# A change to a kernel

A Trainium2 kernel in Tile. Each change is traced through the code before it is run; then its result is given, and at the end why.

## The inputs

From the reference program:

~~~python
D_MODEL = 1024
BATCH = 1
SEQ = 256
DEPTH = 2
HEAD_DIM = 64
MOBA_HEADS = 8
SB_HEADS = 8
MOBA_WIDTH = MOBA_HEADS * HEAD_DIM
SB_WIDTH = SB_HEADS * HEAD_DIM
ATTN_IN = 3 * (MOBA_WIDTH + SB_WIDTH)
ATTN_OUT = MOBA_WIDTH + SB_WIDTH
MOBA_BLOCK = 256
MOBA_TOPK = 3
MOBA_Q_CHUNK = 32
SB_Q_BLOCK = 128
ROPE_THETA = 500000.0
ROPE_DIMS = HEAD_DIM // 4
GDN_HEADS = 8
GDN_HEAD_DIM = 128
GDN_WIDTH = GDN_HEADS * GDN_HEAD_DIM
GDN_IN = 4 * GDN_WIDTH + 2 * GDN_HEADS
GDN_CONV = 4
GDN_CHUNK = 64
FFN_HIDDEN = -(-8 * D_MODEL // (3 * 256)) * 256
N_EVEN = (DEPTH + 1) // 2
N_ODD = DEPTH // 2
EPS = 1e-6
CTX_LEN = 256
GRID_W = 64
D_FF = 2816
N_MOD = 9
D_MIX = 1024
F_GROUPS = 4
F_GROUP_DIM = 64
F_W = F_GROUPS * F_GROUP_DIM
CONV_HEADS = 4
CONV_HEAD_DIM = 64
CONV_W = CONV_HEADS * CONV_HEAD_DIM
CONV_K = 3
MLA_HEADS = 8
QK_NOPE = 64
QK_ROPE = 32
V_DIM = 64
Q_LORA = 384
KV_LORA = 256
MLA_OUT = MLA_HEADS * V_DIM
ROPE_BASE = 10000.0
AXIS_ROPE = QK_ROPE // 2
Q_BLOCK = 128
def setup_inputs(seed=0):
    out = dict(first_inputs(seed))
    for name, value in second_inputs(seed + 1).items():
        if name != "x":
            out[name + "_2"] = value
    return out
def setup_inputs(seed=0):
    import zlib
    import numpy as np
    out = dict(_drawn_inputs(seed))
    spreads = {}
    factors = {'norm_mix_g': 2.749,
     'gdn_norm_g': 4.95,
     'ctx_2': 3.817,
     'ffn1_norm_2': 8.0,
     'mix_norm_2': 5.676,
     'q_norm_2': 38.927,
     'kv_norm_2': 41.057,
     'ffn2_norm_2': 42.153,
     'final_norm_2': 8.129}
    for name, (base, spread) in spreads.items():
        noise = np.random.default_rng([zlib.crc32(name.encode()), seed]).standard_normal(out[name].shape)
        drawn = base * np.exp(spread * noise) if base else spread * noise
        out[name] = jnp.asarray(drawn.astype(out[name].dtype))
    for name, factor in factors.items():
        out[name] = (out[name] * factor).astype(out[name].dtype)
    return out
~~~

## The kernel

This version passes the check below. Parts that the changes do not touch are left out, as marked.

~~~python
import math
from contextlib import ExitStack
import numpy as np
import concourse.bass as bass
import concourse.tile as tile
from concourse import mybir
F32 = mybir.dt.float32
F32R = mybir.dt.float32r
I32 = mybir.dt.int32
AF = mybir.ActivationFunctionType
OP = mybir.AluOpType
AX = mybir.AxisListType
T = 256
D = 1024
KT = D // 128
FT = 2816 // 128
EPS = 1e-6
MODS_IN, MODS_OUT = 6, 10
THIRDS = [(0, 8), (8, 15), (15, 22)]
UNIT = 1024
NEG = -1.0e30
LOG_SET = "natural_log_exp_and_others"
SILU_SET = "silu_and_others"
ATTN_SCALE = 96.0 ** -0.5
def _mods(name, l, ch):
    return [("mod", (name, l, ch, kt), [(name, l, kt * 128, ch * 1024, 1024)]) for kt in range(KT)]
def _cols(key, name, l, c0, w=128, kts=KT):
    return ("mat", key, [(name, l, kt * 128, c0, w) for kt in range(kts)])
def _rows(key, name, l, m, k0, k1):
    return ("mat", key, [(name, l, k * 128, m * 128, 128) for k in range(k0, k1)])
def _spread(units, mods, every):
    out, mods = mods[:3], mods[3:]
    for i, u in enumerate(units):
        out.append(u)
        if i % every == every - 1 and mods:
            out.append(mods.pop(0))
    return out + mods
def _evenly(units, mods, a, b):
    n = len(units) - a - b
    out, k = [], 0
    for i, u in enumerate(units):
        out.append(u)
        while k < len(mods) and i >= a + k * n // len(mods):
            out.append(mods[k])
            k += 1
    return out
def _ffn_units(key, win, wout, l):
    u = []
    for t, (j0, j1) in enumerate(THIRDS):
        for j in range(j0, j1):
            u.append(_cols((key, "g", j), win, l, j * 128))
            u.append(_cols((key, "u", j), win, l, 2816 + j * 128))
        for m in range(KT):
            u.append(_rows((key, "o", t, m), wout, l, m, j0, j1))
    return u
# ... lines 56 to 69 left out
def plan():
    def A(l, *chs):
        return sum([_mods("ada_w", l, c) for c in chs], [])
    def B(l, *chs):
        return sum([_mods("w_mod_2", l, c) for c in chs], [])
# ... lines 75 to 98 left out
    u += _evenly(_ffn_units(("f", 1), "ffn_w_in", "ffn_w_out", 1), B(0, 1, 2), MODS_IN, MODS_OUT)
    u += _evenly(_ffn_units(("f1", 0), "ffn1_w_in_2", "ffn1_w_out_2", 0), B(0, 3, 4, 5, 6, 7), MODS_IN, MODS_OUT)
    u += _spread(_mix_units(0), B(0, 8), 2)
    u += _evenly(_ffn_units(("f2", 0), "ffn2_w_in_2", "ffn2_w_out_2", 0), B(1, 0, 1, 2, 3), MODS_IN, MODS_OUT)
    u += _evenly(_ffn_units(("f1", 1), "ffn1_w_in_2", "ffn1_w_out_2", 1), B(1, 4, 5, 6, 7), MODS_IN, MODS_OUT)
    u += _spread(_mix_units(1), B(1, 8), 2)
    u += _ffn_units(("f2", 1), "ffn2_w_in_2", "ffn2_w_out_2", 1)
    return u
PLAN = plan()
WIDTH = [sum(b[4] for b in x[2]) for x in PLAN]
OFFS = np.concatenate([[0], np.cumsum([w * 128 for w in WIDTH])]).tolist()
WTOTAL = OFFS[-1]
def pack_weights(inp):
# ... lines 112 to 117 left out
    arr["w_kr"] = np.tile(inp["w_in_2"][:, :, 1664:1696], (1, 1, 4))
# ... lines 119 to 128 left out
    for (kind, key, blocks), w, o in zip(PLAN, WIDTH, OFFS):
        v = out[o:o + 128 * w].reshape(128, w)
        c = 0
        for name, l, r0, c0, cw in blocks:
            a = arr[name] if l is None else arr[name][l]
            v[:, c:c + cw] = a[r0:r0 + 128, c0:c0 + cw]
            c += cw
    return out
def _vec(v):
    return np.ascontiguousarray(v.reshape(-1, 128).T)
COLS = {}
def _col_plan():
    o = 0
    for name, n in (("norm_mix_g", 16), ("norm_ffn_g", 16), ("ada_b", 96), ("final_norm_g", 8),
                    ("gdn_conv", 96), ("gdn_norm_g", 1), ("a_log", 1), ("dt", 1), ("c", 8),
                    ("b_mod_2", 144), ("ffn1_norm_2", 16), ("mix_norm_2", 16), ("ffn2_norm_2", 16),
                    ("final_norm_2", 8), ("conv_w_2", 12), ("q_norm_2", 6), ("kv_norm_2", 4),
                    ("c_2", 8), ("c_ctx_2", 8), ("inv_freq", 1)):
        COLS[name] = (o, n)
        o += n
    return o
NCOL = _col_plan()
def pack_cols(i):
    def pad(v):
        p = np.zeros((128, 1), np.float32)
        p[:v.size, 0] = v
        return p
    def lay(v):
        return np.concatenate([_vec(v[l]) for l in range(v.shape[0])], axis=1)
# ... lines 158 to 162 left out
    parts = {
        "norm_mix_g": lay(i["norm_mix_g"]), "norm_ffn_g": lay(i["norm_ffn_g"]), "ada_b": lay(i["ada_b"]),
        "final_norm_g": _vec(i["final_norm_g"]), "gdn_conv": conv1, "gdn_norm_g": _vec(i["gdn_norm_g"][0]),
        "a_log": pad(i["gdn_a_log"][0]), "dt": pad(i["gdn_dt_bias"][0]), "c": _vec(i["c"][0]),
        "b_mod_2": lay(i["b_mod_2"]), "ffn1_norm_2": lay(i["ffn1_norm_2"]), "mix_norm_2": lay(i["mix_norm_2"]),
        "ffn2_norm_2": lay(i["ffn2_norm_2"]), "final_norm_2": _vec(i["final_norm_2"]), "conv_w_2": conv2,
        "q_norm_2": lay(i["q_norm_2"]), "kv_norm_2": lay(i["kv_norm_2"]), "c_2": _vec(i["c_2"][0]),
# ... lines 170 to 172 left out
def constants():
# ... lines 174 to 188 left out
    st = np.where(p[:, None] < p[None, :], 0.0, NEG)
# ... lines 190 to 219 left out
    for g in range(2):
        s = slice(64 * g, 64 * g + 64)
        dd[s, 64 * g:64 * g + 64] = np.cos(ad) / 128.0
        dd[s, 128 + 64 * g:128 + 64 * g + 64] = np.sin(ad) / 128.0
# ... lines 224 to 229 left out
    c["rope2"] = np.concatenate([np.tile(np.cos(ang), (4, 1)), np.tile(np.sin(ang), (4, 1))], 1)
    return {k: np.ascontiguousarray(v.astype(np.float32)) for k, v in c.items()}
CONST = constants()
CONST_GROUPS = (("ident", "ones", "triu"),
# ... lines 234 to 236 left out
    def __init__(self, hi, lo):
        self.hi, self.lo = hi, lo
PHASES = {
    "attn": {"h": (512, 8), "qz": (512, 6), "v": (512, 4), "u": (256, 4), "og": (512, 8), "pz": (768, 3),
             "sm": (512, 2), "e": (768, 1), "pt": (768, 1), "tab": (512, 1), "t": (256, 2)},
    "ffn1": {"h": (512, 8), "t": (256, 4), "s": (256, 3), "hid": (512, 11), "macc": (1024, 2)},
    "ffn2": {"h": (512, 16), "t": (256, 4), "s": (512, 2), "hid": (512, 18), "macc": (1024, 2)},
    "gdn": {"h": (512, 8), "t": (256, 2), "qk": (512, 5), "v": (256, 5), "at": (384, 4), "lt": (384, 4),
            "vb": (256, 4), "dec": (384, 2), "kb": (256, 1), "m": (512, 2), "dt": (512, 3), "d": (512, 2),
            "y": (512, 2), "uu": (512, 2), "os": (512, 4), "ga": (256, 3)},
    "mix": {"h": (512, 18), "t": (256, 2), "raw": (512, 6), "tmp": (512, 4), "o": (512, 8), "p": (512, 2),
            "pt": (512, 2), "ru": (256, 1)},
}
LEAD = 2
TAIL = 3
class Builder:
    RAW, RAWM, SPL = 6, 3, 5
    LOOK, LOOKS = 12, 3
    def __init__(self, tc, es, a):
        self.tc, self.nc, self.a = tc, tc.nc, a
        def pool(name, bufs=1, **k):
            return es.enter_context(tc.tile_pool(name=name, bufs=bufs, **k))
        self.cp = pool("const")
        self.xp = pool("x")
        self.rp = pool("raw", self.RAW)
        self.rm = pool("rawm", self.RAWM)
        self.sp = pool("spl", self.SPL)
        self.np_ = pool("norm")
        self.sm = pool("small", 4)
        self.pp = pool("psum", space=bass.MemoryType.PSUM)
        self.pos = self.pd = self.ps = 0
        self.raw, self.spl = {}, {}
        self.mod = {}
        self.unsettled = None
        self.nt = 0
        self.pes = None
    def phase(self, name):
        if self.pes is not None:
            self.pes.close()
        self.pes = ExitStack()
        if name:
            self.tags = PHASES[name]
            self.wp = self.pes.enter_context(self.tc.tile_pool(name=name, bufs=1, reuse_waits="tile"))
    def t(self, tag, n=None, dt=F32):
        self.nt += 1
        c, b = self.tags[tag]
        return self.wp.tile([128, n or c], dt, name=f"{tag}_{self.nt}", tag=tag, bufs=b)
    def col(self, n):
        self.nt += 1
        return self.sm.tile([128, n], F32, name=f"s{self.nt}", tag="s")
    def keep(self, n, name):
        return self.cp.tile([128, n], F32, name=name)
    def nrm(self, tag, n, bufs):
        self.nt += 1
        return self.np_.tile([128, n], F32, name=f"{tag}_{self.nt}", tag=tag, bufs=bufs)
    def psum(self, tag, bufs):
        self.nt += 1
        return self.pp.tile([128, 512], F32, name=f"p{tag}_{self.nt}", tag=tag, bufs=bufs)
    def mm(self):
        return self.psum("mm", 3)
    def ax(self):
        return self.psum("ax", 3)
    def pump(self):
        nc = self.nc
        while self.pd < min(len(PLAN), self.pos + self.LOOK):
            kind, n, i = PLAN[self.pd][0], WIDTH[self.pd], self.pd
            p, tag = (self.rm, "rawm") if kind == "mod" else (self.rp, "raw")
            t = p.tile([128, UNIT], F32, name=f"r{i}", tag=tag)
            nc.sync.dma_start(t[:, :n], self.a["w"][OFFS[i]:OFFS[i] + 128 * n].rearrange("(p c) -> p c", p=128))
            self.raw[i] = t
            self.pd += 1
        ahead, i = 0, self.pos
        while i < self.pd and ahead < self.LOOKS:
            if PLAN[i][0] == "mat":
                ahead += 1
                if i >= self.ps:
                    n = WIDTH[i]
                    r = self.raw.pop(i)
                    h = self.sp.tile([128, UNIT], F32R, name=f"h{i}", tag="wh")
                    lo = self.sp.tile([128, UNIT], F32R, name=f"l{i}", tag="wl")
                    nc.scalar.copy(h[:, :n], r[:, :n])
                    nc.vector.tensor_tensor(lo[:, :n], r[:, :n], h[:, :n].bitcast(F32), op=OP.subtract)
                    self.spl[i] = Unit(h, lo)
                    self.ps = i + 1
            i += 1
    def get(self, key):
        self.flush()
        i = self.pos
        assert PLAN[i][1] == key, (PLAN[i][1], key)
        self.pump()
        self.pos += 1
        return self.spl.pop(i)
    def flush(self):
        while self.pos < len(PLAN) and PLAN[self.pos][0] == "mod":
            self.pump()
            r = self.raw.pop(self.pos)
            self.mod_unit(PLAN[self.pos][1], r)
            self.pos += 1
    def mm3(self, out, u, j, ah, al, start, stop, w=128):
        nc = self.nc
        wh, wl = u.hi[:, j * w:j * w + w], u.lo[:, j * w:j * w + w]
        nc.tensor.matmul(out, wh, ah, start=start, stop=False)
        nc.tensor.matmul(out, wh, al, start=False, stop=False)
        nc.tensor.matmul(out, wl, ah, start=False, stop=stop)
    def mmt(self, out, ah, al, u, j, start, stop, w=512):
        nc = self.nc
        wh, wl = u.hi[:, j * w:j * w + w], u.lo[:, j * w:j * w + w]
        nc.tensor.matmul(out, ah, wh, start=start, stop=False)
        nc.tensor.matmul(out, ah, wl, start=False, stop=False)
        nc.tensor.matmul(out, al, wh, start=False, stop=stop)
    def gemm(self, u, h, c0, c1, p=None):
        p = self.mm()[:, :c1 - c0] if p is None else p
        k = len(h)
        for j, (ah, al) in enumerate(h):
            self.mm3(p, u, j, ah[:, c0:c1], al[:, c0:c1], j == 0, j == k - 1)
        return p
    def lead(self, units, h, c0, c1):
        ps = [(self.ax if i % 2 else self.mm)()[:, :c1 - c0] for i in range(len(units))]
        k = len(h)
        for j, (ah, al) in enumerate(h):
            for u, p in zip(units, ps):
                self.mm3(p, u, j, ah[:, c0:c1], al[:, c0:c1], j == 0, j == k - 1)
        return ps
    def pair(self, tag, n):
        if n <= T:
            t = self.t(tag, 512, F32R)
            return t[:, :n], t[:, T:T + n]
        return self.t(tag, 512, F32R)[:, :n], self.t(tag, 512, F32R)[:, :n]
    def split(self, src, hi, lo):
        self.nc.scalar.copy(hi, src)
        self.nc.vector.tensor_tensor(lo, src, hi.bitcast(F32), op=OP.subtract)
        return hi, lo
    def log_set(self):
        self.tc.keep_in_program_order(self.nc.scalar.preload_act_table_set(LOG_SET))
    def mod_unit(self, key, r):
        self.settle()
        name, l, ch, kt = key
        s0, ns = (0, 1) if name == "ada_w" else (1, 2)
        if kt == 0:
            self.acc_mod = "macc" in self.tags
            if self.acc_mod:
                self.macc = [self.t("macc") for _ in range(ns)]
            else:
                self.pmod = self.psum("md", 1)
        if not self.acc_mod:
            self.mod_rows(self.pmod, self.cond[:, kt, :], r, kt == 0, kt == KT - 1)
            if kt == KT - 1:
                self.mod_end(key, self.pmod)
            return
        for s, a in enumerate(self.macc):
            e = self.mod_engine(s, kt)
            w = self.cond[:, kt, s0 + s:s0 + s + 1]
            if kt == 0:
                e.tensor_scalar(a, r, w, None, op0=OP.mult)
            else:
                e.scalar_tensor_tensor(a, r, w, a, op0=OP.mult, op1=OP.add)
        if kt == KT - 1:
            self.unsettled = key, s0, self.macc
    def mod_engine(self, s, kt):
        return self.nc.vector
    def mod_rows(self, p, w, r, start, stop):
        for g in range(4):
            self.nc.tensor.matmul(p[32 * g:32 * g + 32, :256], w, r[:, 256 * g:256 * g + 256],
                                  start=start, stop=stop)
    def settle(self):
        if self.unsettled is not None:
            key, s0, acc = self.unsettled
            self.unsettled = None
            p = self.psum("md", 1)
            for s, a in enumerate(acc):
                self.mod_rows(p, self.pick[:, s0 + s, :], a, s == 0, s == len(acc) - 1)
            self.mod_end(key, p)
    def mod_end(self, key, p):
        nc = self.nc
        name, l, ch, _ = key
        e = self.sm.tile([128, 256], F32, name=f"me{name}{l}{ch}", tag="me", bufs=1)
# ... lines 413 to 416 left out
        v = q[:, :256].rearrange("p (h g q) -> p g h q", h=2, g=4)
        ns = 1 if name == "ada_w" else 2
        t = self.keep(8 * ns, f"mod_{name}_{l}_{ch}")
        o, _ = COLS["ada_b" if ns == 1 else "b_mod_2"]
        nch = 6 if ns == 1 else 9
        b = self.cols[:, o + (l * nch + ch) * 8:o + (l * nch + ch) * 8 + 8]
        for s in range(ns):
            nc.vector.tensor_tensor(t[:, 8 * s:8 * s + 8].rearrange("p (g h) -> p g h", h=2),
                                    v[:, :, :, s if ns == 1 else 1 + s],
                                    b.rearrange("p (g h) -> p g h", h=2), op=OP.add)
            if ns == 2 and ch in (2, 8):
                nc.vector.tensor_scalar(t[:, 8 * s:8 * s + 8], t[:, 8 * s:8 * s + 8], 0.5, None, op0=OP.mult)
        self.mod[name, l, ch] = t
    def gain(self, name, l, gname, ch):
        t = self.mod[name, l, ch]
        o = COLS[gname][0] + 8 * l
        ns = 1 if name == "ada_w" else 2
        r = self.keep(8 * ns, f"gain_{name}_{l}_{ch}")
        for s in range(ns):
            self.nc.vector.scalar_tensor_tensor(r[:, 8 * s:8 * s + 8], t[:, 8 * s:8 * s + 8], 1.0,
                                                self.cols[:, o:o + 8], op0=OP.add, op1=OP.mult)
        return r
    def rsq(self, ss, inv):
        nc = self.nc
        r, y, a = self.nrm("r", T, 3), self.nrm("y", T, 2), self.nrm("a", T, 2)
        nc.scalar.activation(y, ss, AF.Ln, scale=inv, bias=self.eps)
        nc.scalar.activation(y, y, AF.Exp, scale=-0.5)
        nc.vector.tensor_tensor(a, y, y, op=OP.mult)
        nc.vector.scalar_tensor_tensor(a, ss, EPS / inv, a, op0=OP.add, op1=OP.mult)
        nc.vector.tensor_scalar(a, a, -0.5 * inv, 1.5, op0=OP.mult, op1=OP.add)
        nc.vector.tensor_tensor(r, y, a, op=OP.mult)
        return r
    def stats(self, total=KT):
        return {"acc": None, "first": {}, "n": {}, "total": total, "p": {}}
    def push(self, st, src, c0, c1):
        nc, tot = self.nc, st["total"]
        s = self.nrm("sq", 512, 2)
        c = slice(c0, c1)
        nc.scalar.activation(s[:, c], src[:, c], AF.Square)
        for g in range(c0 // T, c1 // T):
            n = st["n"][g] = st["n"].get(g, 0) + 1
            if n == 1:
                st["first"][g] = s
        if 1 < n < tot:
            if st["acc"] is None:
                st["acc"] = self.nrm("acc", 512, 1)
            a = st["acc"][:, c]
            e = nc.gpsimd if n < tot - 1 else nc.vector
            e.tensor_tensor(a, st["first"][c0 // T][:, c] if n == 2 else a, s[:, c], op=OP.add)
        if n == tot:
            for g in range(c0 // T, c1 // T):
                p = st["p"][g] = (self.ax() if g else self.psum("nm", 1))[:, :T]
                cg = slice(g * T, g * T + T)
                if tot > 1:
                    a = st["acc"] if tot > 2 else st["first"][g]
                    nc.tensor.matmul(p, self.ones, a[:, cg], start=True, stop=False)
                nc.tensor.matmul(p, self.ones, s[:, cg], start=tot == 1, stop=True)
    def enter(self, st, ns, A, B, lead):
        nc = self.nc
        h = [self.pair("h", ns * T) for _ in range(KT)]
        for s in range(ns):
            c = slice(s * T, s * T + T)
            r = self.rsq(st["p"][s], 1.0 / D)
            for k in range(KT):
                t = self.t("t")
                a, b = A[:, 8 * s + k:8 * s + k + 1], B[:, 8 * s + k:8 * s + k + 1]
                nc.vector.scalar_tensor_tensor(t, self.x[k][:, c], a, r, op0=OP.mult, op1=OP.mult)
                nc.scalar.activation(h[k][0][:, c], t, AF.Identity, bias=b)
                nc.vector.scalar_tensor_tensor(h[k][1][:, c], t, b, h[k][0][:, c].bitcast(F32),
                                               op0=OP.add, op1=OP.subtract)
            lead(h, s)
        return h
    def resid(self, m, p, c0, c1, gate):
        for s in range(c0 // T, c1 // T):
            v = self.x[m][:, s * T:s * T + T]
            self.nc.vector.scalar_tensor_tensor(v, p[:, s * T - c0:s * T + T - c0],
                                                gate[:, 8 * s + m:8 * s + m + 1], v, op0=OP.mult, op1=OP.add)
    def project_out(self, units, src, ns, gate, st, tail=True):
        n = ns * T
        lead = KT - TAIL if ns > 1 and tail else KT
        for m in range(lead):
            p = self.gemm(self.get(units(m)), src, 0, n)
            self.resid(m, p, 0, n, gate())
            if st is not None:
                self.push(st, self.x[m], 0, n)
        if lead < KT:
            us = [self.get(units(m)) for m in range(lead, KT)]
            for s in range(ns):
                for m in range(lead, KT):
                    p = self.gemm(us[m - lead], src, s * T, s * T + T)
                    self.resid(m, p, s * T, s * T + T, gate())
                    self.push(st, self.x[m], s * T, s * T + T)
    def ffn(self, key, st, ns, A, B, gate, more):
        nc = self.nc
        n = ns * T
        hid, us = {}, {}
        def act(j, pg, pu, c0, c1):
            s = self.t("s", n if ns > 1 else T)
            nc.scalar.activation(s[:, :c1 - c0], pg, AF.Silu)
            nc.vector.tensor_tensor(s[:, :c1 - c0], s[:, :c1 - c0], pu, op=OP.mult)
            if j not in hid:
                hid[j] = self.pair("hid", n)
            self.split(s[:, :c1 - c0], hid[j][0][:, c0:c1], hid[j][1][:, c0:c1])
        def lead(h, s):
            if s == 0:
                for j in range(LEAD):
                    us[j] = (self.get((key, "g", j)), self.get((key, "u", j)))
            ps = self.lead([u for j in range(LEAD) for u in us[j]], h, s * T, s * T + T)
            for j in range(LEAD):
                pg, pu = ps[2 * j:2 * j + 2]
                c = (s * T, s * T + T)
                act(j, pg, pu, *c)
        h = self.enter(st, ns, A, B, lead)
        new = self.stats() if more else None
        for t, (j0, j1) in enumerate(THIRDS):
            for j in range(max(j0, LEAD), j1):
                pg = self.gemm(self.get((key, "g", j)), h, 0, n)
                pu = self.gemm(self.get((key, "u", j)), h, 0, n)
                act(j, pg, pu, 0, n)
            if t == 2:
                self.log_set()
            self.project_out(lambda m: (key, "o", t, m), [hid[j] for j in range(j0, j1)], ns, gate,
                             new if t == 2 else None, tail=t == 2)
        return new
    def rope_tables(self):
        nc = self.nc
        pi = self.sm.tile([128, T], I32, name="pos_i", tag="me", bufs=1)
        nc.scalar.dma_start(pi, bass.AP(tensor=self.a["pos"].tensor, offset=self.a["pos"].offset,
                                        ap=[[0, 128], [1, T]]))
        ang, kk, rr = self.t("u"), self.t("u"), self.t("u")
        nc.vector.tensor_copy(kk, pi)
        o = COLS["inv_freq"][0]
        nc.vector.tensor_scalar(ang, kk, self.cols[:, o:o + 1], None, op0=OP.mult)
        tab = self.t("tab")
        magic = 12582912.0
        c1, c2 = 6.28125, 0.0019350051879882812
        c3 = 2 * math.pi - c1 - c2
        for i, (sh, add) in enumerate(((0.25, math.pi / 2), (0.0, 0.0))):
            nc.vector.tensor_scalar(kk, ang, 1 / (2 * math.pi), sh, op0=OP.mult, op1=OP.add)
            nc.vector.tensor_scalar(kk, kk, magic, None, op0=OP.add)
            nc.vector.tensor_scalar(kk, kk, magic, None, op0=OP.subtract)
            nc.vector.scalar_tensor_tensor(rr, kk, -c1, ang, op0=OP.mult, op1=OP.add)
            nc.vector.scalar_tensor_tensor(rr, kk, -c2, rr, op0=OP.mult, op1=OP.add)
            nc.vector.scalar_tensor_tensor(rr, kk, -c3, rr, op0=OP.mult, op1=OP.add)
            if add:
                nc.vector.tensor_scalar(rr, rr, add, None, op0=OP.add)
            nc.vector.tensor_scalar(rr, rr, math.pi, -math.pi, op0=OP.min, op1=OP.max)
            nc.scalar.activation(tab[:, i * T:i * T + T], rr, AF.Sin)
        return tab[:, :T], tab[:, T:]
    def vproj(self, key, h):
        ps = [self.mm(), self.mm()]
        for g in range(4):
            u = self.get((key, g))
            for i in range(2):
                kt = 2 * g + i
                ah, al = h[kt]
                for tt in range(2):
                    s = slice(128 * tt, 128 * tt + 128)
                    self.mmt(ps[tt], ah[:, s], al[:, s], u, i, kt == 0, kt == KT - 1)
        out = []
        for tt in range(2):
# ... lines 578 to 581 left out
    def headsplit(self, src):
        z = self.t("qz")
        self.nc.scalar.activation(z[:, :T], src, AF.Copy, scale=self.c["half"][:, 0:1])
        self.nc.vector.tensor_scalar(z[:, T:], src, self.c["half"][:, 1:2], None, op0=OP.mult)
        return z
    def av(self, pt, v, hp):
        nc = self.nc
        o = self.ax()
        for a in range(2):
            r = o[64 * a:64 * a + 64, :]
            h = slice((2 * hp + a) * 64, (2 * hp + a) * 64 + 64)
            nc.tensor.matmul(r[:, 0:128], v[0][:, h], pt[:, a, 0:128], start=True, stop=True)
            nc.tensor.matmul(r[:, 128:256], v[0][:, h], pt[:, a, 128:256], start=True, stop=False)
            nc.tensor.matmul(r[:, 128:256], v[1][:, h], pt[:, a, 256:384], start=False, stop=True)
        return self.split(o[:, :T], *self.pair("og", T))
    def moba_proj(self, h):
        nc = self.nc
        cos, sin = self.rope
        qz, ks = [], []
        for m in range(4):
            pq = self.gemm(self.get(("qa", m)), h, 0, T)
            pk = self.gemm(self.get(("ka", m)), h, 0, T)
            for p, i in ((pq, 0), (pk, 1)):
# ... lines 605 to 610 left out
                if i:
                    kk = self.x[m][:, T:]
                    nc.vector.tensor_tensor(kk, t, u, op=OP.add)
                    ks.append(kk)
                else:
                    nc.vector.tensor_tensor(t, t, u, op=OP.add)
                    qz.append(self.headsplit(t))
        return qz, ks, self.vproj("va", h)
    def softmax_rows(self, s, na, scale, P):
        nc = self.nc
        mx, tot = self.col(na), self.col(na)
        nc.vector.tensor_reduce(mx, s, axis=AX.X, op=OP.max)
        nc.vector.tensor_scalar(mx, mx, -scale, None, op0=OP.mult)
        for a in range(na):
            nc.scalar.activation(P[:, a], s[:, a], AF.Exp, scale=scale, bias=mx[:, a:a + 1],
                                 accum_out=tot[:, a:a + 1])
        nc.vector.reciprocal(tot, tot)
        for a in range(na):
            nc.vector.tensor_scalar(P[:, a], P[:, a], tot[:, a:a + 1], None, op0=OP.mult)
    def moba_scores(self, qkv, hp):
        nc = self.nc
        qz, ks, v = qkv
        P = self.t("pz").rearrange("p (a k) -> p a k", a=2)
        for qt in range(2):
            n = 128 * (qt + 1)
            s = self.mm().rearrange("p (a k) -> p a k", a=2)[:, :, :n]
            for a in range(2):
                q0 = a * T + qt * 128
                nc.tensor.matmul(s[:, a], qz[hp][:, q0:q0 + 128], ks[hp][:, :n], start=True, stop=True)
            sm = self.t("sm").rearrange("p (a k) -> p a k", a=2)[:, :, :n]
            mask = self.c["m_causal"][:, T - n:]
            nc.vector.tensor_tensor(sm, s, mask[:, None, :].to_broadcast([128, 2, n]), op=OP.add)
            self.softmax_rows(sm, 2, 0.125, P[:, :, 128 * qt:128 * qt + n])
        return P
    def moba_values(self, qkv, hp, P):
        nc = self.nc
        pt = self.t("pt").rearrange("p (a k) -> p a k", a=2)
        for a in range(2):
            p = self.ax()
            for i in range(3):
                nc.tensor.transpose(p[:, i * 128:i * 128 + 128], P[:, a, i * 128:i * 128 + 128], self.ident)
            (nc.scalar.copy if a else nc.vector.tensor_copy)(pt[:, a], p[:, :384])
        return self.av(pt, qkv[2], hp)
    def sb_proj(self, h):
        nc = self.nc
        qz, ks = [], []
        for m in range(4):
            pq = self.gemm(self.get(("qb", m)), h, 0, T)
            pk = self.gemm(self.get(("kb", m)), h, 0, T)
            qz.append(self.headsplit(pq))
            kk = self.x[4 + m][:, T:]
            nc.scalar.copy(kk, pk)
            ks.append(kk)
        return qz, ks, self.vproj("vb", h)
    def sb_scores(self, qkv, hp):
# ... lines 666 to 668 left out
        for a in range(2):
# ... lines 670 to 672 left out
            nc.tensor.matmul(s[:, 256:384], ks[hp][:, 128:256], qz[hp][:, o + 128:o + 256], start=True, stop=True)
            nc.vector.scalar_tensor_tensor(z[:, a], s[:, :384], 0.125, self.c["m_sb"], op0=OP.mult, op1=OP.add)
        nc.scalar.activation(e, z, AF.Abs)
        nc.scalar.activation(e, e, AF.Exp, scale=-1.0)
        nc.scalar.activation(e, e, AF.Ln, bias=1.0)
        nc.vector.scalar_tensor_tensor(e, z, 0.0, e, op0=OP.max, op1=OP.add)
        return z, e
    def sb_weights(self, z, e):
        nc = self.nc
        tl = self.c["tril"]
        for a in range(2):
            c = self.ax()
            nc.tensor.matmul(c[:, 0:128], tl, e[:, a, 0:128], start=True, stop=True)
            nc.tensor.matmul(c[:, 128:256], tl, e[:, a, 128:256], start=True, stop=False)
            nc.tensor.matmul(c[:, 128:256], self.ones, e[:, a, 256:384], start=False, stop=True)
            nc.tensor.matmul(c[:, 256:384], tl, e[:, a, 256:384], start=True, stop=True)
            nc.vector.tensor_tensor(z[:, a], z[:, a], c[:, :384], op=OP.subtract)
        nc.scalar.activation(z, z, AF.Exp)
    def attention(self, st, A, B, gate):
        h = self.enter(st, 1, A, B, lambda h, s: None)
        qa = self.moba_proj(h)
        P, oa, ob, ze = {}, [], [], {}
# ... lines 695 to 700 left out
        for i in range(6):
# ... lines 702 to 705 left out
            if i > 1:
                ob.append(self.av(ze[i - 2][0], qb[2], i - 2))
        new = self.stats()
        for s, o in ((0, oa), (1, ob)):
            for m in range(0, 8, 2):
                u = self.get(("ao", s, m))
                for i in range(2):
                    p = self.mm()[:, :T]
                    for j in range(4):
                        self.mm3(p, u, 4 * i + j, o[j][0], o[j][1], j == 0, j == 3)
                    self.resid(m + i, p, 0, T, gate())
                    if s:
                        self.push(new, self.x[m + i], 0, T)
# ... lines 719 to 749 left out
    def conv4(self, y, p, i):
        nc = self.nc
        o = COLS["gdn_conv"][0] + 4 * i
        w = [self.cols[:, o + j:o + j + 1] for j in range(4)]
        nc.vector.tensor_scalar(y, p, w[3], None, op0=OP.mult)
        for sft in (1, 2, 3):
            nc.vector.scalar_tensor_tensor(y[:, sft:], p[:, :T - sft], w[3 - sft], y[:, sft:],
                                           op0=OP.mult, op1=OP.add)
# ... lines 758 to 776 left out
    def bcol(self, i):
        return self.gb[:, i:i + 1].to_broadcast([128, 128])
# ... lines 779 to 781 left out
        at, lt = self.t("at"), self.t("lt")
# ... lines 783 to 814 left out
    def gdn_inverse(self, lts):
        nc = self.nc
        lev = self.c["m_lev"]
        def masked(n, pair):
            m = self.t("m")
            mv = m.rearrange("p (h b t) -> p h b t", h=2, b=2)
            for a in range(2):
                nc.gpsimd.tensor_tensor(mv[:, a], pair[a].rearrange("p (b t) -> p b t", b=3)[:, 0::2, :],
                                        lev[:, None, n * 128:n * 128 + 128].to_broadcast([128, 2, 128]), op=OP.mult)
            return m
        def tr(src):
            p = self.ax()
            for i in range(4):
                nc.tensor.transpose(p[:, i * 128:i * 128 + 128], src[:, i * 128:i * 128 + 128], self.ident)
            t = self.t("d")
            nc.scalar.copy(t, p)
            return t
        def prod(a, b):
            p = self.ax()
            for i in range(4):
                s = slice(i * 128, i * 128 + 128)
                nc.tensor.matmul(p[:, s], a[:, s], b[:, s], start=True, stop=True)
            return p
        G = range(len(lts))
# ... lines 839 to 862 left out
    def gdn_chain(self, heads, qkv):
        nc = self.nc
        mats = [self.gdn_mats(hd, *t) for hd, t in zip(heads, qkv)]
        G = range(len(heads) // 2)
# ... lines 867 to 907 left out
        return out
    def gdn(self, st, A, B, gate):
        nc = self.nc
        h = self.enter(st, 1, A, B, lambda h, s: None)
# ... lines 912 to 920 left out
        new = self.stats()
# ... lines 922 to 933 left out
    def mix(self, l, st, A, B, gate, ns):
        nc, c = self.nc, self.c
        no = T * ns
        raw, us = {}, {}
        first = (("kv", l, 0), ("kv", l, 1), ("kr", l), ("ql", l, 0))
        def put(key, p, c0, c1):
            if key not in raw:
                raw[key] = self.t("raw")
            nc.scalar.copy(raw[key][:, c0:c1], p)
        def lead(h, s):
            if s == 0:
                for key in first:
                    us[key] = self.get(key)
            for key in first:
                if key[0] != "ql" or s < ns:
                    cc = (s * T, s * T + T)
                    put(key, self.gemm(us[key], h, *cc), *cc)
        def normed(tiles, gname, cols):
            o = COLS[gname][0] + len(tiles) * l
            for s in range(cols // T):
                cc = slice(s * T, s * T + T)
                st = self.stats(len(tiles))
                for t in tiles:
                    self.push(st, t, s * T, s * T + T)
                r = self.rsq(st["p"][s], 1.0 / (128 * len(tiles)))
                for j, t in enumerate(tiles):
                    nc.vector.scalar_tensor_tensor(t[:, cc], t[:, cc], self.cols[:, o + j:o + j + 1], r,
                                                   op0=OP.mult, op1=OP.mult)
# ... lines 962 to 970 left out
        o = self.fourier(l, h, ns) + self.conv(l, h, ns)
        kv = [self.split(t, *self.pair("h", 512)) for t in kv]
        u = self.get(("uv", l))
        V = []
        for tt in range(4):
            ps = self.mm()
            s = slice(128 * tt, 128 * tt + 128)
            for kt in range(2):
                self.mmt(ps, kv[kt][0][:, s], kv[kt][1][:, s], u, kt, kt == 0, kt == 1)
# ... lines 980 to 982 left out
        K = []
        for p in range(4):
# ... lines 985 to 992 left out
            K += [a, b]
        ql = [self.split(t[:, :no], *self.pair("h", no)) for t in ql]
        for p in range(4):
            u = self.get(("uq", l, p))
            Q = []
            for i in range(2):
# ... lines 999 to 1002 left out
                nc.scalar.copy(q[:, :no], ps[:, :no])
                self.rope2(q, slice(64, 96) if i == 0 else slice(0, 32))
                Q.append(q)
            out = self.t("o")
            for s in range(ns):
                self.attend(Q, K[2 * p:2 * p + 2], V, p, s * T, 512 if s == 0 else 256, out)
            o.append(out)
        src = [self.split(t[:, :no], *self.pair("h", no)) for t in o]
        new = self.stats()
        self.project_out(lambda m: ("mo", l, m), src, ns, gate, new)
        return new
    def fourier(self, l, h, ns):
        nc, c = self.nc, self.c
        no = T * ns
        us, out = [], []
        for j in range(2):
            p = self.gemm(self.get(("f", l, j)), h, 0, no)
            t = self.t("tmp")
            nc.scalar.copy(t[:, :no], p)
            us.append(t)
            out.append(self.t("o"))
        for s in range(ns):
            P = []
            for nt in range(2):
                ps = self.ax()
                for j in range(2):
                    a = s * T + nt * 128
                    nc.tensor.matmul(ps[:, 256 * j:256 * j + 256], us[j][:, a:a + 128], c["dft_d"],
                                     start=True, stop=True)
                P.append(self.t("tmp"))
                nc.scalar.copy(P[nt], ps)
            for j in range(2):
                ps = self.ax()
                for i in range(4):
                    nt, cs = divmod(i, 2)
                    nc.tensor.matmul(ps[:, :T], P[nt][:, 256 * j + 128 * cs:256 * j + 128 * cs + 128],
                                     c["dft_n"][:, 512 * nt + 256 * cs:512 * nt + 256 * cs + 256],
                                     start=i == 0, stop=i == 3)
                nc.vector.tensor_copy(out[j][:, s * T:s * T + T], ps[:, :T])
        return out
    def conv(self, l, h, ns):
# ... lines 1044 to 1050 left out
        for j in range(2):
# ... lines 1052 to 1059 left out
            nc.vector.scalar_tensor_tensor(yv[:, :, 1:], gv[:, :, :T - 1], w[0], yv[:, :, 1:],
                                           op0=OP.mult, op1=OP.add)
            nc.vector.scalar_tensor_tensor(yv[:, :, :T - 1], gv[:, :, 1:], w[2], yv[:, :, :T - 1],
                                           op0=OP.mult, op1=OP.add)
            out.append(y)
        for j in range(2):
# ... lines 1066 to 1068 left out
    def rope2(self, t, rows):
        nc = self.nc
        ps = self.ax()
        nc.tensor.matmul(ps[:, :T], self.c["rot2"], t[:, :T], start=True, stop=True)
        u = self.t("ru")
        tab = self.c["rope2"]
        nc.vector.tensor_tensor(u[rows], ps[rows, :T], tab[rows, T:], op=OP.mult)
        nc.vector.tensor_tensor(t[rows, :T], t[rows, :T], tab[rows, :T], op=OP.mult)
        nc.vector.tensor_tensor(t[rows, :T], t[rows, :T], u[rows], op=OP.add)
    def attend(self, Q, K, V, hp, t0, nk, out):
        nc = self.nc
# ... lines 1080 to 1082 left out
        for a in range(2):
            hd = slice(64 * (2 * hp + a), 64 * (2 * hp + a) + 64)
            for qt in range(2):
                q = slice(t0 + 128 * qt, t0 + 128 * qt + 128)
                s = self.mm()
                nc.tensor.matmul(s[:, :nk], Q[a][:, q], K[a][:, k0:], start=True, stop=True)
                P = self.t("p")
# ... lines 1090 to 1099 left out
    def load_consts(self, i, tag):
        names = CONST_GROUPS[i]
        n = sum(CONST[x].shape[1] for x in names)
        t = self.cp.tile([128, n], F32, name=f"const{i}", tag=tag)
        self.nc.scalar.dma_start(t, self.a[f"const{i}"])
        o, c = 0, {}
        for x in names:
            c[x] = t[:, o:o + CONST[x].shape[1]]
            o += CONST[x].shape[1]
        return c
    def scaled(self, st, gname):
        r = self.rsq(st["p"][0], 1.0 / D)
        o = COLS[gname][0]
        for k in range(KT):
            v = self.x[k][:, :T]
            self.nc.vector.scalar_tensor_tensor(v, v, self.cols[:, o + k:o + k + 1], r, op0=OP.mult, op1=OP.mult)
            yield k, v
    def build(self):
        nc, a = self.nc, self.a
        self.cols = self.keep(NCOL, "cols")
        nc.scalar.dma_start(self.cols, a["cols"])
        self.x = []
        for k in range(KT):
            t = self.xp.tile([128, 512], F32, name=f"x{k}")
            nc.scalar.dma_start(t[:, :T], a["xT"][:, k])
            self.x.append(t)
        g0 = self.load_consts(0, "cst0")
        self.ident, self.ones, self.triu = g0["ident"], g0["ones"], g0["triu"]
        self.c = self.load_consts(1, "cst1")
        self.eps = self.keep(1, "eps")
        nc.vector.memset(self.eps, EPS)
        cond = self.cp.tile([128, KT, 32], F32, name="cond")
        self.cond = cond
        nc.gpsimd.memset(cond, 0.0)
        self.pick = self.cp.tile([128, 3, 32], F32, name="pick")
        nc.gpsimd.memset(self.pick, 0.0)
        for i, n in enumerate(("c", "c_2", "c_ctx_2")):
            nc.gpsimd.memset(self.pick[:, i, i:i + 1], 1.0)
            o = COLS[n][0]
            nc.scalar.activation(cond[:, :, i], self.cols[:, o:o + 8], AF.Silu)
        self.phase("attn")
        self.rope = self.rope_tables()
        self.log_set()
        st = self.stats()
        for k in range(KT):
            self.push(st, self.x[k], 0, T)
        def mods(name, l, i, gname):
            self.flush()
            self.settle()
            return self.gain(name, l, gname, i + 1), self.mod[name, l, i], lambda: self.mod[name, l, i + 2]
        for l in range(2):
            if l:
                self.phase("gdn")
            A, B, gate = mods("ada_w", l, 0, "norm_mix_g")
            st = (self.gdn if l else self.attention)(st, A, B, gate)
            self.dump(f"x{2 * l}")
            self.phase("ffn1")
            A, B, gate = mods("ada_w", l, 3, "norm_ffn_g")
            st = self.ffn(("f", l), st, 1, A, B, gate, True)
            self.dump(f"x{2 * l + 1}")
        new = self.stats()
        for k in range(KT):
            nc.scalar.dma_start(self.x[k][:, T:], a["ctxT"][:, k])
            self.push(new, self.x[k], T, 512)
        for k, v in self.scaled(st, "final_norm_g"):
            self.push(new, self.x[k], 0, T)
        self.dump("x3")
        self.c = self.load_consts(2, "cst1")
        st = new
        w = "w_mod_2"
        for l in range(2):
            last = l == 1
            self.phase("ffn2")
            A, B, gate = mods(w, l, 0, "ffn1_norm_2")
            st = self.ffn(("f1", l), st, 2, A, B, gate, True)
            self.dump(f"y{l}a")
            self.phase("mix")
            A, B, gate = mods(w, l, 3, "mix_norm_2")
            st = self.mix(l, st, A, B, gate, 1 if last else 2)
            self.dump(f"y{l}b")
            self.phase("ffn1" if last else "ffn2")
            A, B, gate = mods(w, l, 6, "ffn2_norm_2")
            st = self.ffn(("f2", l), st, 1 if last else 2, A, B, gate, True)
            self.dump(f"y{l}c")
        for k, v in self.scaled(st, "final_norm_2"):
            (nc.sync if k % 2 else nc.scalar).dma_start(a["out"][:, k], v)
        self.phase(None)
        assert self.pos == len(PLAN)
    def dump(self, name):
        pass
def body(tc, a):
    with ExitStack() as es:
        Builder(tc, es, a).build()
def arrays(inputs):
    inp = {k: np.asarray(v) for k, v in inputs.items()}
    r = {"w": pack_weights(inp), "cols": pack_cols(inp), "pos": np.ascontiguousarray(inp["positions"]).reshape(1, T)}
    for n, k in (("xT", "x"), ("ctxT", "ctx_2")):
        r[n] = np.ascontiguousarray(inp[k][0].T.reshape(KT, 128, T).transpose(1, 0, 2))
    for i, names in enumerate(CONST_GROUPS):
        r[f"const{i}"] = np.ascontiguousarray(np.concatenate([CONST[x] for x in names], axis=1))
    return r
def kernel(**inputs):
    import concourse.bacc as _bacc
    import concourse.tile as _tile
    from concourse import mybir as _mybir
    from concourse.bass_utils import run_bass_kernel_spmd as _run
    nc = _bacc.Bacc("TRN2", target_bir_lowering=False, num_devices=1)
    data = arrays(inputs)
    a = {}
    for name, v in data.items():
        a[name] = nc.dram_tensor(name, v.shape, _mybir.dt.from_np(v.dtype), kind="ExternalInput").ap()
    a["out"] = nc.dram_tensor("out", (128, KT, T), F32, kind="ExternalOutput").ap()
# ... lines 1212 to 1217 left out
~~~

## The check

Each version is built for the chip and then run in the instruction-level simulator with its race detector on. The run must end, and the outputs must be finite and agree with the reference within bounds. A version can fail by a data race, a semaphore race, a deadlock, NaN or inf, wrong values, a read of memory that it has not written, or a refusal by the build. The simulator fills memory that was never written with NaN and refuses most reads of bytes that still belong to an earlier tile. Tile gives a tile its slot at its first write; tiles of one tag take their slots in the order in which the code first writes them, while other ready work may be reordered; a deadlock over slots is found when the kernel is built.

## Change 1, to the kernel above

~~~diff
--- before.py
+++ after.py
@@ -270,6 +270,7 @@
         self.unsettled = None
         self.nt = 0
         self.pes = None
+        self.early = {}
     def phase(self, name):
         if self.pes is not None:
             self.pes.close()
@@ -279,6 +280,9 @@
             self.wp = self.pes.enter_context(self.tc.tile_pool(name=name, bufs=1, reuse_waits="tile"))
     def t(self, tag, n=None, dt=F32):
         self.nt += 1
+        if tag in self.early:
+            c, b = self.early[tag]
+            return self.ep.tile([128, n or c], dt, name=f"{tag}_{self.nt}", tag=tag, bufs=b)
         c, b = self.tags[tag]
         return self.wp.tile([128, n or c], dt, name=f"{tag}_{self.nt}", tag=tag, bufs=b)
     def col(self, n):
@@ -471,21 +475,25 @@
                     a = st["acc"] if tot > 2 else st["first"][g]
                     nc.tensor.matmul(p, self.ones, a[:, cg], start=True, stop=False)
                 nc.tensor.matmul(p, self.ones, s[:, cg], start=tot == 1, stop=True)
-    def enter(self, st, ns, A, B, lead):
-        nc = self.nc
-        h = [self.pair("h", ns * T) for _ in range(KT)]
-        for s in range(ns):
-            c = slice(s * T, s * T + T)
-            r = self.rsq(st["p"][s], 1.0 / D)
-            for k in range(KT):
-                t = self.t("t")
-                a, b = A[:, 8 * s + k:8 * s + k + 1], B[:, 8 * s + k:8 * s + k + 1]
-                nc.vector.scalar_tensor_tensor(t, self.x[k][:, c], a, r, op0=OP.mult, op1=OP.mult)
-                nc.scalar.activation(h[k][0][:, c], t, AF.Identity, bias=b)
-                nc.vector.scalar_tensor_tensor(h[k][1][:, c], t, b, h[k][0][:, c].bitcast(F32),
-                                               op0=OP.add, op1=OP.subtract)
+    def enter(self, st, ns, A, B, lead, early=None):
+        h = early or [self.pair("h", ns * T) for _ in range(KT)]
+        if early:
+            lead(h, 1)
+        for s in range(1 if early else ns):
+            self.enter_stream(st, s, A, B, h)
             lead(h, s)
         return h
+    def enter_stream(self, st, s, A, B, h):
+        nc = self.nc
+        c = slice(s * T, s * T + T)
+        r = self.rsq(st["p"][s], 1.0 / D)
+        for k in range(KT):
+            t = self.t("t")
+            a, b = A[:, 8 * s + k:8 * s + k + 1], B[:, 8 * s + k:8 * s + k + 1]
+            nc.vector.scalar_tensor_tensor(t, self.x[k][:, c], a, r, op0=OP.mult, op1=OP.mult)
+            nc.scalar.activation(h[k][0][:, c], t, AF.Identity, bias=b)
+            nc.vector.scalar_tensor_tensor(h[k][1][:, c], t, b, h[k][0][:, c].bitcast(F32),
+                                           op0=OP.add, op1=OP.subtract)
     def resid(self, m, p, c0, c1, gate):
         for s in range(c0 // T, c1 // T):
             v = self.x[m][:, s * T:s * T + T]
@@ -506,7 +514,7 @@
                     p = self.gemm(us[m - lead], src, s * T, s * T + T)
                     self.resid(m, p, s * T, s * T + T, gate())
                     self.push(st, self.x[m], s * T, s * T + T)
-    def ffn(self, key, st, ns, A, B, gate, more):
+    def ffn(self, key, st, ns, A, B, gate, more, early=None, before_last=None):
         nc = self.nc
         n = ns * T
         hid, us = {}, {}
@@ -518,7 +526,7 @@
                 hid[j] = self.pair("hid", n)
             self.split(s[:, :c1 - c0], hid[j][0][:, c0:c1], hid[j][1][:, c0:c1])
         def lead(h, s):
-            if s == 0:
+            if not us:
                 for j in range(LEAD):
                     us[j] = (self.get((key, "g", j)), self.get((key, "u", j)))
             ps = self.lead([u for j in range(LEAD) for u in us[j]], h, s * T, s * T + T)
@@ -526,7 +534,7 @@
                 pg, pu = ps[2 * j:2 * j + 2]
                 c = (s * T, s * T + T)
                 act(j, pg, pu, *c)
-        h = self.enter(st, ns, A, B, lead)
+        h = self.enter(st, ns, A, B, lead, early)
         new = self.stats() if more else None
         for t, (j0, j1) in enumerate(THIRDS):
             for j in range(max(j0, LEAD), j1):
@@ -535,6 +543,8 @@
                 act(j, pg, pu, 0, n)
             if t == 2:
                 self.log_set()
+                if before_last:
+                    before_last()
             self.project_out(lambda m: (key, "o", t, m), [hid[j] for j in range(j0, j1)], ns, gate,
                              new if t == 2 else None, tail=t == 2)
         return new
@@ -1147,6 +1157,17 @@
             self.flush()
             self.settle()
             return self.gain(name, l, gname, i + 1), self.mod[name, l, i], lambda: self.mod[name, l, i + 2]
+        first = {}
+        def context():
+            new = first["st"] = self.stats()
+            for k in range(KT):
+                nc.scalar.dma_start(self.x[k][:, T:], a["ctxT"][:, k])
+                self.push(new, self.x[k], T, 512)
+            self.early = {"h": (512, 16)}
+            h = first["h"] = [self.pair("h", 512) for _ in range(KT)]
+            self.early = {}
+            first["mods"] = self.gain("w_mod_2", 0, "ffn1_norm_2", 1), self.mod["w_mod_2", 0, 0]
+            self.enter_stream(new, 1, *first["mods"], h)
         for l in range(2):
             if l:
                 self.phase("gdn")
@@ -1154,13 +1175,13 @@
             st = (self.gdn if l else self.attention)(st, A, B, gate)
             self.dump(f"x{2 * l}")
             self.phase("ffn1")
+            es2 = ExitStack()
+            if l:
+                self.ep = es2.enter_context(self.tc.tile_pool(name="early", bufs=1, side="right", reuse_waits="tile"))
             A, B, gate = mods("ada_w", l, 3, "norm_ffn_g")
-            st = self.ffn(("f", l), st, 1, A, B, gate, True)
+            st = self.ffn(("f", l), st, 1, A, B, gate, True, before_last=context if l else None)
             self.dump(f"x{2 * l + 1}")
-        new = self.stats()
-        for k in range(KT):
-            nc.scalar.dma_start(self.x[k][:, T:], a["ctxT"][:, k])
-            self.push(new, self.x[k], T, 512)
+        new = first["st"]
         for k, v in self.scaled(st, "final_norm_g"):
             self.push(new, self.x[k], 0, T)
         self.dump("x3")
@@ -1169,9 +1190,16 @@
         w = "w_mod_2"
         for l in range(2):
             last = l == 1
-            self.phase("ffn2")
-            A, B, gate = mods(w, l, 0, "ffn1_norm_2")
-            st = self.ffn(("f1", l), st, 2, A, B, gate, True)
+            if l:
+                self.phase("ffn2")
+                A, B, gate = mods(w, l, 0, "ffn1_norm_2")
+                st = self.ffn(("f1", l), st, 2, A, B, gate, True)
+            else:
+                self.phase("ffn2")
+                self.flush()
+                self.settle()
+                st = self.ffn(("f1", 0), st, 2, *first["mods"], lambda: self.mod[w, 0, 2], True, early=first["h"])
+                es2.close()
             self.dump(f"y{l}a")
             self.phase("mix")
             A, B, gate = mods(w, l, 3, "mix_norm_2")
~~~

### Trace

1. The diff, hunk by hunk.
- `self.early = {}` in `__init__`; `t()` sends a tag found in `self.early` to pool `self.ep`.
- `enter` is split: `enter_stream` does one stream. With `early`, `lead(h, 1)` comes first, then only stream 0 is entered.
- `ffn` gains `early` and `before_last`; `lead` fetches its units under `if not us`; `before_last()` runs after `log_set()` when `t == 2`, before the last `project_out`.
- `build` gains `context()`: a stats object, DMAs into `x[k][:, T:]`, eight pushes over columns 256..512, 16 `h` tiles from `ep`, a gain, and `enter_stream(new, 1, ...)`.
- Pool `early` opens on the right in the second `ffn1` phase; `new = first["st"]` replaces the fresh stats; the first `ffn2` uses `first["h"]`, then `es2.close()`.

2. Space. Pool `ffn1` holds 8·2048 + 4·1024 + 3·1024 + 11·2048 + 2·4096 = 54272 bytes per partition. `early` adds 16·2048 = 32768, giving 87040. The `gdn` phase is 16384+2048+10240+5120+6144+6144+4096+3072+1024+4096+6144+4096+4096+4096+8192+3072 = 88064, which fits over the same permanent pools. The first `ffn2` phase never asks its own pool for `h`, so it is 53248 + 32768 = 86016. Neither overlap passes the `gdn` peak. The left and right sides also make the closing order of `ffn1` and `early` independent of each other.

3. Are the modulations ready when `context()` reads them? The FFN has 24+22+22 = 68 units. `_evenly` with 6 and 10 spreads 16 mod units over 52: unit k follows index 6 + k·52//16. Chunk 1 of `w_mod_2` ends at index 28, and chunk 2 ends at 54. The third part's g/u units are 46..59, so every mod unit of this list is consumed before `before_last()`. Chunk 1 is settled by the `self.settle()` at the head of the next `mod_unit`. Chunk 0 lies in the plan lines left out; the later printed lists for layer 0 hold only 1 to 8, so its place is not shown. Chunk 2 stays unsettled in `macc`, and is read through a lambda only after the explicit `flush` and `settle` before the f1 FFN.

4. Who writes `x[k][:, T:]`, and does the running FFN touch it? That FFN has ns = 1: `resid` touches columns 0..256 only, and its pushes cover 0..T. The DMA writes 256..512, and Tile orders it against earlier users of the same tile. Disjoint columns and tracked dependencies close this.

5. The early `h`. `pair("h", 512)` takes the branch `n > T`, two tiles each, so 8 pairs make 16 tiles for 16 slots with no reuse. `enter_stream(..., 1, ...)` writes columns 256..512 of both halves for k = 0, 3 and 7 alike. `lead(h, 1)` reads exactly 256..512. Stream 0 is written by `enter_stream(st, 0, ...)` before `lead(h, 0)`, and the full-width `gemm` follows both. No unwritten column is read.

6. Weight slots in the reversed lead. `if not us` fetches g0, u0, g1, u1 on the first call, stream 1. Four of five split slots are held through both streams, and the second call reuses them. `hid[j]` is created by the first `act` and reused by the second. Nothing sticks here.

7. The norm scratch inside `context()`. `push` takes `sq` with 2 slots and `acc` with `self.nrm("acc", 512, 1)`: one slot. Trip k = 0: n = 1, `first[1] = s`. Trip k = 1: n = 2, `st["acc"]` is None, so a tile, call it A, is made and A[:, 256:512] is written. Trips k = 2..6 add into it. Trip k = 7: n = 8, two matmuls into an `ax` bank. `rsq(st["p"][1])` reads that bank. The object keeps `st["acc"]` = A.

8. Who takes the `acc` slot next? Directly after `before_last()`, `project_out(..., new if t == 2 ...)` pushes into the FFN's own `new = self.stats()`. On m = 0, n = 1. On m = 1, n = 2 and its `acc` is None, so a second tile B of tag `acc` is made. With one slot, B's first write needs A released. `context()` stands before `project_out`, so A is first written before B.

9. Has A its last access by then? After the FFN, `new = first["st"]`, and `for k, v in self.scaled(st, "final_norm_g"): self.push(new, self.x[k], 0, T)`. For group 0: k = 0 gives n = 1; k = 1 gives n = 2. The test `if st["acc"] is None` is false, since A is still kept, so `a = st["acc"][:, c]` is A[:, 0:256], written at k = 1..6 and read by the matmul at k = 7. A therefore has accessors after B's whole life in program order.

10. Can those accessors run before B? `scaled` begins with `r = self.rsq(st["p"][0], 1.0 / D)`, where `st` is the FFN's stats. That bank is filled by the ones matmul over B and the last square. Each `v` needs `r`, and each group 0 push on A needs the square of `v`. So A's release waits for the pushes, these for `r`, `r` for the matmul reading B, and B for A's slot. Reordering cannot break it, as every link is data or the single slot. Earlier, the context and group 0 pushes both came after the FFN's accumulator was finished, so the one slot sufficed.

11. Remaining places. `nm` has one bank, but the FFN's statistic is read by `rsq` before the next group 0 statistic is written. `ax` has three banks, and `context()` reads its statistic at once. New operands are existing engine operations on SBUF and PSUM with the same dtypes.

12. Weighing: space, early columns, weight slots and modulation order show no fault in the printed lines. The `acc` slot cycle of steps 7 to 10 depends on no timing and is met while slots are assigned, before any value exists. The forecast is a deadlock found at build.

Verdict before the run: it deadlocks (chance of passing: 4 in 100).

### Result

The version deadlocked.

~~~text
DeadlockException: Deadlock detected!
Tile acc_1038_9782 (needed by I-9783, InstTensorTensor from kernel.py::469) is waiting for a slot of tag 'acc' of pool 'norm' (bufs=1); all of that tag's slots are held by acc_999_9632.
Tile sq_1040_9813 (needed by I-9814, InstActivation from kernel.py::459) is waiting for a slot of tag 'sq' of pool 'norm' (bufs=2); all of that tag's slots are held by sq_1035_9749, sq_1037_9780.
Tile h342_10065 (needed by I-10067, InstTensorCopy from kernel.py::321) is waiting for a slot of tag 'wh' of pool 'spl' (bufs=5); all of that tag's slots are held by h337_9914, h338_9946, h339_10047, h340_10053, h341_10059.
Tile r352_10334 (needed by I-10335, InstDMACopy from kernel.py::309) is waiting for a slot of tag 'raw' of pool 'raw' (bufs=6); all of that tag's slots are held by r342_9784, r343_9816, r345_9880, r347_9944, r349_10051, r351_10063.
Tile r495_15092 (needed by I-15093, InstDMACopy from kernel.py::309) is waiting for a slot of tag 'rawm' of pool 'rawm' (bufs=3); all of that tag's slots are held by r488_14778, r490_14820, r493_15080.
If the tiles on a line above must be live at the same time, raise bufs= for their tag or give some of them another tag.
  line 1240, in kernel: with _tile.TileContext(nc) as tc:
~~~

## Trying a fix

Steps 7 to 10 found this: acc_999_9632 is the context's tile, acc_1038_9782 the FFN's, in the one slot of tag acc. Once group 1 is reduced, the stats object must drop its tile, so group 0 takes a fresh one; this costs no SBUF, unlike bufs=2.

~~~diff
--- before.py
+++ after.py
@@ -1164,4 +1164,5 @@
                 nc.scalar.dma_start(self.x[k][:, T:], a["ctxT"][:, k])
                 self.push(new, self.x[k], T, 512)
+            new["acc"] = None
             self.early = {"h": (512, 16)}
             h = first["h"] = [self.pair("h", 512) for _ in range(KT)]
~~~

The last use of the context's tile becomes the group 1 ones matmul, ahead of the FFN's accumulator. Group 0 later finds None at n = 2 and makes a third tile, so the slot serves three lifetimes in turn. Its own matmul reads columns 0 to 255, all written. Pool sizes stay the same. The remaining risk is a fault that the deadlock hid, in the early pool's placement or the reversed lead; steps 2, 5 and 6 speak against one. Chance of passing: 88 in 100.

The patched version passed the check.

The pass confirms that dropping the context's tile ends the deadlock, and that nothing hidden behind it fails the check; the patched version was not run on a chip. The patch cures the fault for the check. It adds no wait beyond the slot's normal turns and gives up no part of the change: the context is still entered before the last `project_out`.

## Why change 1 failed

A tile holds its slot until its last access, and the next tile of a one-slot tag waits for that; the message's "slots are held by" wording and Tile's tracking of every accessor give the rule. Before the change, every use of the FFN's accumulator came before the context and group 0 pushes in program order, so their shared accumulator never stood ahead of something it depended on.

On a chip. The build stops while the instructions are being ordered, so no program exists and nothing reaches a chip.

The trace in hindsight. Steps 7 to 10 decided the case, and they hold: the one `acc` slot goes to the tile first written in `context()`, and that tile is kept for later pushes that depend on the FFN's accumulator.

The counts on which the other steps rest also hold when recounted: the pool bytes, the 68 FFN units, the `_evenly` indices 28 and 54, and the 16 `h` slots.

Step 3 left the place of chunk 0 open, because it rests on a left-out plan line. The pass of the patched version, which leaves the plan as it was, shows that the chunk is ready when `context()` reads it.

To carry over. When the first write of a tile is moved ahead of that of another tile of the same tag, and the tag's slots cannot hold both, check whether the first tile is still used after the second is written, and whether that use depends on the second.
